# Two-layer transformer trunk: multi-branch mixer, dense and expert feed-forward blocks

A Trainium2 kernel in raw Bass, and a series of changes to it. Each change is traced through the code, then its result is given.

The kernel runs two layers on one NeuronCore; each has a mixer with attention, convolution and retention branches, followed by a dense feed-forward in the first layer and routed experts in the second. Weights stream by DMA into a three-slot ring, ACT copies each half tile to `w_hi`, the DVE forms the remainder `w_lo`, and the PE multiplies with both parts into PSUM. The expert part loops over a run-time number of items: it gathers tokens with a selection matrix, runs seven hidden blocks and scatters the result into `acc`. ACT and the DVE drain PSUM, and order between engines comes from explicit semaphores such as `landed`, `hi_done`, `lo_done` and `sub_used`. Chains of dependent instructions on one engine are ordered by `Chain.link`, which increments a semaphore and waits for it.

## The inputs

The reference program's inputs, by name, type and shape:

~~~text
x: float32 [1, 256, 1024]
w_in: float32 [2, 1024, 7960]
cmp_pos: float32 [2, 2, 32, 64]
cmp_w1: float32 [2, 2, 2048, 256]
cmp_b1: float32 [2, 2, 256]
cmp_w2: float32 [2, 2, 256, 64]
cmp_b2: float32 [2, 2, 64]
conv_w: float32 [2, 3, 512]
ret_gn_g: float32 [2, 512]
ret_gn_b: float32 [2, 512]
w_br: float32 [2, 3, 512, 1024]
w_out: float32 [2, 1024, 1024]
ln1_g: float32 [2, 1024]
ln1_b: float32 [2, 1024]
ln2_g: float32 [2, 1024]
ln2_b: float32 [2, 1024]
ffn_gate: float32 [1, 1024, 3584]
ffn_up: float32 [1, 1024, 3584]
ffn_down: float32 [1, 3584, 1024]
moe_router: float32 [1, 1024, 8]
moe_gate: float32 [1, 8, 1024, 3584]
moe_up: float32 [1, 8, 1024, 3584]
moe_down: float32 [1, 8, 3584, 1024]
~~~

## The kernel

This version passes the check below. Parts that the changes do not touch are left out, as marked.

~~~python
from contextlib import ExitStack
import numpy as np
import concourse.bass as bass
from concourse import mybir
F32 = mybir.dt.float32
F32R = mybir.dt.float32r
BF16 = mybir.dt.bfloat16
I32 = mybir.dt.int32
U32 = mybir.dt.uint32
ALU = mybir.AluOpType
ACT = mybir.ActivationFunctionType
AX_X = mybir.AxisListType.X
P = 128
D = 1024
T = 256
TT = T // P
L = 2
DK = D // P
WB = 512
DH = 64
NH = WB // DH
NG = 2
NR = NH // NG
CL, CS = 32, 16
NC = T // CS - 1
CH = 256
RH = 4
RD = WB // RH
FF = 3584
NB = FF // 512
NE = 8
NX = (2 * T) // (P + 1)
NI = NE + NX
EPS = 1e-5
ALPHA = (2.0 * L) ** 0.25
NEG = -1e30
assert T // 64 <= 16 and T <= 512
SUB = 2048
MIX = 46
FFN = 6 * NB
LAYER = MIX + FFN
MOE0 = LAYER + MIX
RING = 3
NTILES = (MOE0 + NE * FFN) // 2
ITEM_TILES = FFN // 2
PA = (0, 1)
SB = 2
TB = 4
YB = 6
MB = 7
ZM = 79
NORM_BANKS = (0, 1, 6, 7)
SCATTER = (MB, TB, TB + 1, YB)
UNITS = (["act"] * 2 + ["dve"] + ["act"] + ["dve"] + ["act"] + ["act"] * 2 + ["dve"] * 2 + ["dve"] * 2
         + ["dve"] * 4 + ["act"] * 2 + ["act"] * 2 + (["act"] * 2 + ["dve"] * 2) * 6)
NU = len(UNITS)
U_CONV_C, U_CONV_H, U_CONV_B, U_RQ, U_RK, U_RV, U_RG, U_BR = 6, 8, 10, 12, 14, 16, 18, 20
STEPS = []
# ... lines 59 to 61 left out
NS = len(STEPS)
STEP0 = 11
RET0 = STEP0 + 2 * NS + 1
GROUP_ENDS = [j for j, s in enumerate(STEPS) if s[0] == "full" and s[3] == 1]
BRANCH0 = 24
OUT0 = 42
FIRST_BRANCH, MID_BRANCH, LAST_BRANCH = 0, 1, 2
C_ID, C_DEC, C_COS, C_SIN, C_IOTA, C_IOTA8, C_TRI8, C_VALID = 0, 128, 1152, 1408, 1664, 1792, 1800, 1864
C_ONES = C_VALID + TT * NC
C_W = C_ONES + NC
B_ID, B_MASK, B_CMP, B_LT, B_ONE = 0, 128, 384, 384 + TT * NC, 512 + TT * NC
B_W = B_ONE + 128
S_POS, S_B1, S_W2K, S_W2V, S_B2K, S_CONV, S_GNG, S_GNB, S_B2V = 0, 256, 260, 516, 644, 645, 657, 661, 665
S_W = S_B2V + DH
def unit_count(u, who):
    return sum(w == who for w in UNITS[:u + 1])
def second_banks(j):
    return sum(k == "cmp" or qt == 1 for k, qt, _, _ in STEPS[:j + 1])
class Chain:
    def __init__(self, eng, sem):
        self.eng, self.sem, self.n = eng, sem, 0
    def mark(self, ins):
        ins.then_inc(self.sem, 1)
        self.n = self.n + 1
    def wait(self):
        self.eng.wait_ge(self.sem, self.n)
    def link(self, ins):
        self.mark(ins)
        self.wait()
def trunk(nc, wstream, x, consts, constb, small, ln, router, out):
    with ExitStack() as ctx:
        def sb(name, shape, dt=F32):
            return ctx.enter_context(nc.sbuf_tensor(name, shape, dt))
        def sem(name):
            return ctx.enter_context(nc.semaphore(name))
# ... lines 97 to 103 left out
        X = sb("X", [P, TT, D])
# ... lines 105 to 108 left out
        V = sb("V", [P, 2, TT, P])
# ... lines 110 to 118 left out
        G = sb("G", [P, 4, T])
# ... lines 120 to 142 left out
        PS = ctx.enter_context(nc.psum_tensor("PS", [P, 8, 512], F32))
# ... lines 144 to 208 left out
        def wait_landed(eng, sub):
            tile = sub // 2
            eng.wait_ge(landed[tile % RING], 16 * (tile // RING + 1))
        def raw_half(slot, half):
            return raw[:, slot, half * SUB:(half + 1) * SUB]
# ... lines 214 to 219 left out
            def tile(slot, src, index):
                sp.wait_ge(lo_done, 2 * index - 2 * RING + 2)
                sp.dma_start(raw[:, slot], src).then_inc(landed[slot], 16)
# ... lines 223 to 241 left out
        def _(pe):
            mm = nc.tensor.matmul
            def sub_ready(s):
                pe.wait_ge(lo_done, s + 1)
# ... lines 246 to 255 left out
            def tm_block(outs, slot, lhs, ks, cols, first, final):
                for bank, tok, c0 in outs:
                    o = PS[:, bank, :]
                    for n, k in enumerate(ks):
                        lh, ll = lhs(k, tok)
                        wh = w_hi[:, slot, n * cols + c0:n * cols + c0 + 512]
                        wl = w_lo[:, slot, n * cols + c0:n * cols + c0 + 512]
                        mm(o, lh, wh, start=(first and n == 0), stop=False)
                        mm(o, lh, wl, start=False, stop=False)
                        last = mm(o, ll, wh, start=False, stop=(final and n == len(ks) - 1))
                return last
# ... lines 267 to 277 left out
            def mixer(l):
                base = LAYER * l
                def unit_free(u):
                    if u >= 2:
                        w = UNITS[u - 2]
                        pe.wait_ge(act_free if w == "act" else dve_free,
                                   unit_count(NU - 1, w) * l + unit_count(u - 2, w))
                def proj(s, u):
                    sub_ready(base + s)
                    unit_free(u)
                    fm_unit(PA[u % 2], (base + s) % RING, (0,) if u == 5 else (0, 1), xT_hi, xT_lo, DK, 2 * P).then_inc(sub_used, 1)
                def compress(s):
                    kv, half = (s - 4) // 2, s % 2
# ... lines 291 to 297 left out
                        def z(a):
                            return a[:, kv * P + jj:kv * P + jj + 8 * (ZM - 1) + 1:8]
# ... lines 300 to 316 left out
                def hidden_to_features():
                    pe.wait_ge(hid_rdy, l + 1)
                    for n in range(4):
                        last = nc.tensor.transpose(PS[:, MB, n * ZM:(n + 1) * ZM], hid[0:ZM, n * P:(n + 1) * P],
                                                   ident[0:ZM, 0:ZM])
                    last.then_inc(ht_ps, 1)
# ... lines 323 to 334 left out
                one_row = cst[0:1, C_ONES:C_ONES + NC]
                def query(h, qt):
                    b = (h % 2) * DH
                    return qT[b:b + DH, h // 2, qt * P:(qt + 1) * P]
# ... lines 339 to 362 left out
                def transposes(j):
                    kind, qt, g, a = STEPS[j]
                    pe.wait_ge(prob_rdy, NS * l + j + 1)
                    if kind == "cmp":
                        for n in range(NH):
                            last = mm(PS[0:NC, TB + n // 4, (n % 4) * P:(n % 4 + 1) * P], cprob[:, n, :], ident,
                                      start=True, stop=True)
                    else:
                        for kb in range(qt + 1):
                            for r in range(NR):
                                last = nc.tensor.transpose(PS[:, TB + kb, r * P:(r + 1) * P],
                                                           prob[:, r, kb * P:(kb + 1) * P], ident)
                    last.then_inc(pt_ps, 1)
                def weighted(j):
                    kind, qt, g, a = STEPS[j]
                    n = NS * l + j + 1
                    pe.wait_ge(ptA_rdy, n)
                    pe.wait_ge(ptD_rdy, second_banks(NS - 1) * l + second_banks(j))
                    if kind == "cmp":
                        return
                    if a == 0:
                        pe.wait_ge(yA_lo, len(GROUP_ENDS) * l + sum(e < j for e in GROUP_ENDS))
                    for par in range(2):
                        o = PS[par * DH:(par + 1) * DH, YB, 0:2 * P]
                        for kb in range(qt + 1):
                            last = mm(o, V[:, a, kb, g * DH:(g + 1) * DH], probT[:, kb * 512 + par * 256:kb * 512 + (par + 1) * 256],
                                      start=(a == 0 and kb == 0), stop=False, skip_group_check=True)
                        if a == 1:
                            last = mm(o, Vc[:, g, :], cprobT[0:NC, (4 * par + 2 * g) * P:(4 * par + 2 * g + 2) * P], start=False,
                                      stop=True, skip_group_check=True)
                    last.then_inc(av_ps, 1)
                def ret_values(t):
                    if t == 0:
                        pe.wait_ge(act_free, unit_count(NU - 1, "act") * l + unit_count(U_RV + 1, "act"))
                    else:
                        pe.wait_ge(rv_rdy, TT * l + t)
                    for h in range(RH):
                        last = nc.tensor.transpose(PS[:, MB, h * P:(h + 1) * P], rvT[:, h, t * P:(t + 1) * P], ident)
                    last.then_inc(rvt_ps, 1)
                def ret_scores(h):
                    bank = SB + h % 2
                    if h >= 2:
                        pe.wait_ge(inn_rdy, RH * l + h - 1)
                    elif h == 0:
                        pe.wait_ge(rot_rdy, 4 * (l + 1))
                    mm(PS[:, bank, 0:T], rkT[:, h, 0:P], rqT[:, h, :], start=True, stop=True)
                    mm(PS[:, bank, T:T + P], rkT[:, h, P:T], rqT[:, h, P:T], start=True, stop=True).then_inc(rs_ps, 1)
# ... lines 410 to 418 left out
                def ret_to_features():
                    pe.wait_ge(on_rdy, l + 1)
                    for h in range(RH):
                        for t in range(TT):
                            last = nc.tensor.transpose(
                                PS[:, SB + h // 2, (h % 2) * T + t * P:(h % 2) * T + (t + 1) * P],
                                onorm[:, t, h * P:(h + 1) * P], ident)
                    last.then_inc(rt_ps, 1)
# ... lines 427 to 443 left out
                    def lhs(k, t):
                        c = (k + 4) % DK
                        return act_hi[:, c, t * P:(t + 1) * P], act_lo[:, c, t * P:(t + 1) * P]
# ... lines 447 to 494 left out
            def dense():
                f0 = MIX
                def up(b, s, which, first=False):
                    banks = (0, 1) if which == "gate" else (6, 7)
                    for n in range(2):
                        sub_ready(s + n)
                        if not first:
                            pe.wait_ge(silu_rdy if which == "gate" else hid_ff, b * 2 + (n - 1))
                        fm_unit(banks[n], (static[0] + n) % RING, (0, 1), xT_hi, xT_lo, DK,
                                2 * P).then_inc(sub_used, 1)
                    static[0] += 2
                def down(b, s, first, final):
                    for n in range(2):
                        sub_ready(s + n)
                        pe.wait_ge(hT_rdy, 2 * b + n + 1)
                        def lhs(k, t):
                            return act_hi[:, k, t * P:(t + 1) * P], act_lo[:, k, t * P:(t + 1) * P]
                        tm_block([(SB + 2 * t + c, t, 512 * c) for t in range(TT) for c in range(2)],
                                 (static[0] + n) % RING, lhs, (2 * n, 2 * n + 1), 1024, first and n == 0,
                                 final and n == 1).then_inc(sub_used, 1)
                    static[0] += 2
# ... lines 516 to 549 left out
            def gather(i):
                pe.wait_ge(pick_rdy, i + 1)
                for k in range(DK):
                    for t in range(TT):
                        last = mm(PS[:, TB + k // 4, (k % 4) * P:(k % 4 + 1) * P], X[:, t, k * P:(k + 1) * P],
                                  pick[:, t, :], start=(t == 0), stop=(t == TT - 1))
                    if k % 4 == 3:
                        last.then_inc(gather_ps, 1)
            def experts():
                pe.wait_ge(table_rdy, 1)
                n_items = pe.value_load(table[0:1, NX + 1:NX + 2], min_val=NE, max_val=NI)
                gather(0)
                def lhs_x(k, t):
                    return xe_hi[:, k, :], xe_lo[:, k, :]
                def lhs_h(k, t):
                    return hT_hi[:, k * P:(k + 1) * P], hT_lo[:, k * P:(k + 1) * P]
                def up_half(s, at, bank, n):
                    sub_ready(s)
                    tm_block([(bank, 0, 0)], at % RING, lhs_x, range(4 * n, 4 * n + 4), 512, n == 0,
                             n == 1).then_inc(sub_used, 1)
                def hidden_transposes(n):
                    pe.wait_ge(ehid_rdy, n + 1)
                    for c in range(4):
                        last = nc.tensor.transpose(PS[:, YB, c * P:(c + 1) * P], hidden_e[:, c * P:(c + 1) * P], ident)
                    last.then_inc(et_ps, 1)
                def up(n, s, at):
                    pe.wait_ge(ehid_rdy, n)
                    for h in range(2):
                        up_half(s + h, at + h, 1, h)
                def down(n, s, at, first, final):
                    pe.wait_ge(ehT_rdy, n + 1)
                    for h in range(2):
                        sub_ready(s + h)
                        tm_block([(SB + c, 0, 512 * c) for c in range(2)], (at + h) % RING, lhs_h,
                                 (2 * h, 2 * h + 1), 1024, first and h == 0, final and h == 1).then_inc(sub_used, 1)
                def body(n, s, at, first=False):
                    up(n, s, at)
                    pe.wait_ge(esilu_rdy, n + 1)
                    up_half(s + 2, at + 2, 0, 0)
                    hidden_transposes(n)
                    up_half(s + 3, at + 3, 0, 1)
                    down(n, s + 4, at + 4, first, False)
                with pe.Fori(0, n_items) as i:
                    s0 = i * FFN + MOE0
                    pe.wait_ge(xe_rdy, i * 2 + 2)
                    pe.wait_ge(esilu_rdy, i * NB)
                    up_half(s0, MOE0, 0, 0)
                    up_half(s0 + 1, MOE0 + 1, 0, 1)
                    pe.wait_ge(pickw_rdy, i + 1)
                    pe.wait_ge(acc_rdy, i * 4)
                    for t in range(TT):
                        last = nc.tensor.transpose(PS[:, MB, t * P:(t + 1) * P], pickw[:, t, :], ident)
                    last.then_inc(wt_ps, 1)
                    body(i * NB, s0 + 2, MOE0 + 2, True)
                    with pe.Fori(1, NB - 1) as b:
                        body(i * NB + b, s0 + b * 6 + 2, MOE0 + 2)
                    n = i * NB + (NB - 1)
                    up(n, s0 + (FFN - 4), MOE0 + 2)
                    gather(i + 1)
                    hidden_transposes(n)
                    down(n, s0 + (FFN - 2), MOE0 + 4, False, True)
                    pe.wait_ge(wt_rdy, i + 1)
                    pe.wait_ge(y_rdy, i + 1)
                    for n in range(4):
                        t, c = divmod(n, 2)
                        mm(PS[:, SCATTER[n], :], pickwT[:, t * P:(t + 1) * P],
                           y_e[:, c * 512:(c + 1) * 512], start=True, stop=True).then_inc(scat_ps, 1)
# ... lines 617 to 628 left out
        def _(act):
            activate = nc.scalar.activation
            chain = Chain(act, act_chain)
            def split(at, k=0):
                if at % 2 == 0:
                    act.wait_ge(landed[at // 2 % RING], (k + (at // 6 + 1)) * 16)
                if at >= RING:
                    act.wait_ge(sub_used, k * 6 + (at - RING + 1))
                activate(w_hi[:, at % RING], raw_half(at // 2 % RING, at % 2), ACT.Copy).then_inc(hi_done, 1)
            def norm(n):
                if n:
# ... lines 640 to 648 left out
            def load_norm(n):
                act.dma_start(lnp[:, :, :], ln[n - 1].partition_broadcast(P)).then_inc(lnp_in, 16)
            def mixer(l):
                base = LAYER * l
                def pa(u):
                    return PS[:, PA[u % 2], :].rearrange("p (c t) -> p c t", c=2)
                def after(s):
                    sub = OUT0 > s >= BRANCH0
                    if not (s in (0, 1, 2, 3, 7, 9, 10, 11, 15, 20, 21, 22, 23) or sub):
                        return
                    act.wait_ge(hi_done, base + s + RING)
                    act.wait_ge(sub_used, base + s + 1)
                    if s < 2:
                        activate(qT[:, 2 * s:2 * s + 2], pa(s), ACT.Copy).then_inc(act_free, 1)
                    elif s == 2:
                        for kv in range(2):
                            activate(zg_hi[:, 3 * kv + 2, :], sm[:, l, S_POS + kv * P:S_POS + (kv + 1) * P], ACT.Copy)
                        for g in range(NG):
                            for par in range(2):
                                last = activate(zg_hi[par * DH:(par + 1) * DH, g::3, :],
                                                pa(2)[g * DH:(g + 1) * DH, :, par::2], ACT.Copy)
                        last.then_inc(z_hi_rdy, 1)
                    elif s == 3:
                        for g in range(NG):
                            for half in range(2):
                                activate(kT[half * DH:(half + 1) * DH, 0, g, :], pa(3)[g * DH:(g + 1) * DH, 0, :],
                                         ACT.Copy)
                        activate(vT[:, 0, :], pa(3)[:, 1, :], ACT.Copy).then_inc(act_free, 1)
                    elif s == 9:
                        activate(ngT[:, :], pa(5)[0:3 * NH, 0, :], ACT.Tanh, scale=0.5).then_inc(act_free, 1)
                    elif s == 7:
                        activate(hid[0:ZM, :], PS[0:ZM, YB, :], ACT.Copy).then_inc(hid_rdy, 1)
                    elif s in (10, 11):
                        c = 2 * (s - 10)
# ... lines 683 to 705 left out
                def merged_hi(half):
                    for n in range(2):
                        act.wait_ge(m_rdy, 4 * l + 2 * half + n + 1)
                        c = 4 * half + 2 * n
                        s = (c + 4) % DK
                        activate(act_hi[:, s:s + 2], merged[:, c:c + 2], ACT.Copy, scale=0.5).then_inc(m_hi, 1)
                def exps(j):
                    kind, qt, g, a = STEPS[j]
                    act.wait_ge(max_rdy, NS * l + j + 1)
                    if kind == "cmp":
                        activate(cprob[:, :, :], cprob[:, :, :], ACT.Exp, scale=DH ** -0.5).then_inc(exp_rdy, 1)
                        return
                    if j:
# ... lines 719 to 724 left out
                def drain_transposes(j):
                    kind, qt, g, a = STEPS[j]
                    act.wait_ge(pt_ps, NS * l + j + 1)
                    if kind == "cmp":
                        activate(cprobT[0:NC, 0:512], PS[0:NC, TB, :], ACT.Copy).then_inc(ptA_rdy, 1)
                    else:
                        activate(probT[:, 0:512], PS[:, TB, :], ACT.Copy).then_inc(ptA_rdy, 1)
                def drain_group(j):
                    kind, qt, g, a = STEPS[j]
                    act.wait_ge(av_ps, 8 * l + sum(s[0] == "full" for s in STEPS[:j + 1]))
                    activate(act_hi[:, 4 + 2 * g:6 + 2 * g, qt * P:(qt + 1) * P],
                             PS[:, YB, 0:2 * P].rearrange("p (c t) -> p c t", c=2), ACT.Copy).then_inc(yA_hi, 1)
                def after_hidden():
                    act.wait_ge(hbias_rdy, l + 1)
                    for n in range(4):
                        off = ZM * n + 32 * (n // 2)
                        last = activate(hidT[:, n, :].rearrange("p (g c) -> p g c", g=NG),
                                        PS[:, MB, off:off + 32].rearrange("p (g c) -> p g c", g=NG)[:, :, 0:NC], ACT.Gelu_apprx_tanh,
                                        bias=hbias[:, n:n + 1])
                    last.then_inc(hidT_rdy, 1)
                for s in range(MIX):
# ... lines 746 to 763 left out
                    if s in (22, 24):
                        t = (s - 22) // 2
                        act.wait_ge(rvt_ps, TT * l + t + 1)
                        activate(rv[:, t, :], PS[:, MB, :], ACT.Copy).then_inc(rv_rdy, 1)
                    if s == RET0:
                        load_norm(2 * l + 1)
# ... lines 770 to 777 left out
            def dense():
                f0 = MIX
                def silu_half(b, s, n, first=False):
                    act.wait_ge(sub_used, s + 1)
                    if not first:
                        act.wait_ge(hid_ff, b * 2 + (n - 1))
                    activate(silu[:, 2 * n:2 * n + 2], PS[:, n, :].rearrange("p (c t) -> p c t", c=2),
                             ACT.Silu).then_inc(silu_rdy, 1)
                def hidden_half(b, n):
                    act.wait_ge(hid_ff, b * 2 + (n + 1))
                    activate(act_hi[:, 2 * n:2 * n + 2], hidden[:, 2 * n:2 * n + 2], ACT.Copy).then_inc(hT_hi_rdy, 1)
                def body(b, k, at):
                    for c in range(6):
                        if c < 2:
                            hidden_half(b, c)
                        elif c < 4:
                            silu_half(b + 1, k * 6 + (at + c), c - 2)
                        split(at + c + RING, k)
# ... lines 796 to 801 left out
                for c in range(4):
                    if c < 2:
                        hidden_half(NB - 1, c)
                    split(f0 + FFN - 4 + c + RING)
            def experts():
                act.wait_ge(table_rdy, 1)
                n_items = act.value_load(table[0:1, NX + 1:NX + 2], min_val=NE, max_val=NI)
                def gather(i):
                    for c in range(2):
                        act.wait_ge(gather_ps, i * 2 + (c + 1))
                        activate(xe_hi[:, 4 * c:4 * c + 4, :], PS[:, TB + c, :].rearrange("p (k t) -> p k t", k=4),
                                 ACT.Copy).then_inc(xe_hi_rdy, 1)
                def silu_block(n, s):
                    act.wait_ge(sub_used, s + 1)
                    act.wait_ge(ehid_rdy, n)
                    activate(silu_e, PS[:, 0, :], ACT.Silu).then_inc(esilu_rdy, 1)
                def hidden_block(n):
                    act.wait_ge(et_ps, n + 1)
                    activate(hT_hi, PS[:, YB, :], ACT.Copy).then_inc(ehT_hi, 1)
                def body(n, k, s):
                    for c in range(6):
                        if c == 3:
                            hidden_block(n)
                            silu_block(n + 1, s + c)
                        split(MOE0 + 2 + c + RING, k)
                gather(0)
                with act.Fori(0, n_items) as i:
                    s0 = i * FFN + MOE0
                    split(MOE0 + RING, i * NB)
                    silu_block(i * NB, s0 + 1)
                    split(MOE0 + 1 + RING, i * NB)
                    act.wait_ge(wt_ps, i + 1)
                    activate(pickwT, PS[:, MB, 0:T], ACT.Copy).then_inc(wt_rdy, 1)
                    body(i * NB, i * NB, s0 + 2)
                    with act.Fori(1, NB - 1) as b:
                        body(i * NB + b, i * NB + b, s0 + b * 6 + 2)
                    k = i * NB + (NB - 1)
                    split(MOE0 + 2 + RING, k)
                    split(MOE0 + 3 + RING, k)
                    gather(i + 1)
                    hidden_block(k)
                    split(MOE0 + 4 + RING, k)
                    split(MOE0 + 5 + RING, k)
                    act.wait_ge(sub_used, s0 + FFN)
                    activate(y_e, PS[:, SB:SB + 2, :].rearrange("p a c -> p (a c)"), ACT.Copy).then_inc(y_rdy, 1)
            act.dma_start(X[:, :, :], x.rearrange("(t p) d -> p t d", p=P)).then_inc(x_in, 16)
# ... lines 848 to 878 left out
        def _(dve):
            v = nc.vector
            chain = Chain(dve, dve_chain)
            def split(at, k=0):
                dve.wait_ge(hi_done, k * 6 + (at + 1))
                v.tensor_tensor(w_lo[:, at % RING], raw_half(at // 2 % RING, at % 2), w_hi[:, at % RING],
                                ALU.subtract).then_inc(lo_done, 1)
            def norm(n):
                if n:
                    if n < 4:
                        dve.wait_ge(sub_used, (MIX, LAYER, MOE0)[n - 1])
                        for t in range(TT):
                            for c in range(2):
# ... lines 892 to 919 left out
            def mixer(l):
                base = LAYER * l
                def pa(u):
                    return PS[:, PA[u % 2], :].rearrange("p (c t) -> p c t", c=2)
# ... lines 924 to 932 left out
                def rotary(dst, u):
                    cos = cosT.unsqueeze(1).broadcast_to([P, 2, T])
                    sin = sinT.unsqueeze(1).broadcast_to([P, 2, T])
                    v.tensor_tensor(dst, pa(u), cos, ALU.mult)
                    v.tensor_tensor(tmp[0:64], pa(u)[64:128], sin[64:128], ALU.mult)
                    v.tensor_tensor(tmp[64:128], pa(u)[0:64], sin[0:64], ALU.mult).then_inc(dve_free, 1)
                    dve.wait_ge(dve_free, unit_count(NU - 1, "dve") * l + unit_count(u, "dve"))
                    v.tensor_tensor(dst, dst, tmp[:, :, :], ALU.add).then_inc(rot_rdy, 1)
# ... lines 941 to 954 left out
                def after(s):
                    dve.wait_ge(lo_done, base + s + RING)
                    if s in (2, 8, 12, 13, 14, 15, 16, 17, 18, 19):
                        dve.wait_ge(sub_used, base + s + 1)
                    if s == 2:
                        dve.wait_ge(z_hi_rdy, l + 1)
# ... lines 961 to 995 left out
                    elif BRANCH0 <= s < OUT0:
# ... lines 997 to 1000 left out
                        for m in range(2):
# ... lines 1002 to 1004 left out
                            else:
                                dve.wait_ge(sub_used, base + s + 1)
                            dve.wait_ge(act_free, unit_count(NU - 1, "act") * l + unit_count(u - 2, "act"))
                            gated(u, b, 4 * half + 2 * m)
# ... lines 1009 to 1015 left out
                def maxima(j):
                    kind, qt, g, a = STEPS[j]
                    dve.wait_ge(s_ps, NS * l + j + 1)
                    if kind == "cmp":
                        s = PS[:, SB:SB + 2, 0:8 * NH].rearrange("p b (i n) -> p b i n", n=16)[:, :, :, 0:NC]
                        dve.wait_ge(pt_ps, NS * l + j)
                        top = stat[:, 0:NH].rearrange("p (b i) -> p b i", b=2)
                        chain.link(v.reduce_max(top, s, AX_X))
                        v.tensor_tensor(cprob[:, :, :].rearrange("p (b i) n -> p b i n", b=2), s,
                                        top.unsqueeze(3).broadcast_to([P, 2, NH // 2, NC]),
                                        ALU.subtract).then_inc(max_rdy, 1)
                        return
                    w = (qt + 1) * P
                    s = PS[:, SB:SB + 2, :].rearrange("p b (r k) -> p (b r) k", r=2)[:, :, 0:w]
                    chain.link(v.reduce_max(stat[:, 0:NR], s, AX_X))
                    v.tensor_scalar(stat[:, 8:8 + NR], stat[:, 0:NR], -DH ** -0.5, None,
                                    ALU.mult).then_inc(max_rdy, 1)
                def normalise(j):
                    kind, qt, g, a = STEPS[j]
                    dve.wait_ge(exp_rdy, NS * l + j + 1)
                    if j == 0:
                        dve.wait_ge(v_rdy, l + 1)
                    gates = gate[:, qt, :].rearrange("p (i par a) -> p par i a", par=2, a=3)
                    if kind == "cmp":
                        w = valid[:, qt, :].unsqueeze(1).broadcast_to([P, NH, NC])
                        chain.link(v.tensor_tensor(cprob[:, :, :], cprob[:, :, :], w, ALU.mult))
                        chain.link(v.reduce_sum(stat[:, 24:24 + NH], cprob[:, :, :], AX_X))
                        chain.link(v.tensor_scalar(stat[:, 24:24 + NH], stat[:, 24:24 + NH], 1e-30, None, ALU.max))
                        chain.link(v.reciprocal(stat[:, 32:32 + NH], stat[:, 24:24 + NH]))
                        chain.link(v.tensor_tensor(stat[:, 40:40 + NH].rearrange("p (b i) -> p b i", b=2),
                                                   stat[:, 32:32 + NH].rearrange("p (b i) -> p b i", b=2),
                                                   gates[:, :, :, 0], ALU.mult))
                        v.tensor_tensor(cprob[:, :, :], cprob[:, :, :],
                                        stat[:, 40:40 + NH].unsqueeze(2).broadcast_to([P, NH, NC]),
                                        ALU.mult).then_inc(prob_rdy, 1)
                        return
                    w = (qt + 1) * P
                    chain.link(v.reciprocal(stat[:, 32:32 + NR], stat[:, 16:16 + NR]))
                    chain.link(v.tensor_tensor(stat[:, 40:40 + NR].rearrange("p (b i) -> p b i", b=2),
                                               stat[:, 32:32 + NR].rearrange("p (b i) -> p b i", b=2),
                                               gates[:, :, 2 * g:2 * g + 2, 1 + a], ALU.mult))
                    v.tensor_tensor(prob[:, :, 0:w], prob[:, :, 0:w],
                                    stat[:, 40:40 + NR].unsqueeze(2).broadcast_to([P, NR, w]),
                                    ALU.mult).then_inc(prob_rdy, 1)
                def drain_transposes(j):
                    kind, qt, g, a = STEPS[j]
                    if kind != "cmp" and qt == 0:
                        return
                    dve.wait_ge(pt_ps, NS * l + j + 1)
                    if kind == "cmp":
                        v.tensor_copy(cprobT[0:NC, 512:1024], PS[0:NC, TB + 1, :]).then_inc(ptD_rdy, 1)
                    else:
                        v.tensor_copy(probT[:, 512:1024], PS[:, TB + 1, :]).then_inc(ptD_rdy, 1)
                def drain_group(j):
                    kind, qt, g, a = STEPS[j]
                    dve.wait_ge(yA_hi, len(GROUP_ENDS) * l + GROUP_ENDS.index(j) + 1)
                    at = (slice(None), slice(4 + 2 * g, 6 + 2 * g), slice(qt * P, (qt + 1) * P))
                    v.tensor_tensor(act_lo[at], PS[:, YB, 0:2 * P].rearrange("p (c t) -> p c t", c=2), act_hi[at],
                                    ALU.subtract).then_inc(yA_lo, 1)
                def decayed(h):
                    dve.wait_ge(rs_ps, RH * l + h + 1)
                    b = h % 2
                    if h >= 2:
                        dve.wait_ge(ra_ps, RH * l + h - 1)
                    v.tensor_tensor(inn[:, b, 0:T], PS[:, SB + b, 0:T], decay[:, h, :], ALU.mult)
                    v.tensor_tensor(inn[:, b, T:T + P], PS[:, SB + b, T:T + P], decay[:, h, 0:P],
                                    ALU.mult).then_inc(inn_rdy, 1)
                def group_norm():
# ... lines 1084 to 1091 left out
                    dve.wait_ge(gstd_rdy, l + 1)
                    chain.link(v.reciprocal(rstd[:, 0:8], rstd[:, 0:8]))
                    for n in range(8):
                        last = v.tensor_scalar(onorm[:, n // RH, (n % RH) * P:(n % RH + 1) * P], o[n], mv[:, n, 0:1],
                                               rstd[:, n:n + 1], ALU.subtract, ALU.mult)
                    last.then_inc(on_rdy, 1)
                def retained():
                    dve.wait_ge(tanh_rdy, l + 1)
                    chain.link(v.scalar_tensor_tensor(rkT, rkT, 1.0, rg[:, :, :], ALU.add, ALU.mult))
                    dve.wait_ge(rt_ps, l + 1)
                    for h in range(RH):
                        last = v.tensor_scalar(bufC[:, h, :], PS[:, SB + h // 2, (h % 2) * T:(h % 2 + 1) * T],
                                               sm[:, l, S_GNG + h:S_GNG + h + 1], sm[:, l, S_GNB + h:S_GNB + h + 1],
                                               ALU.mult, ALU.add)
                    chain.link(last)
                    v.scalar_tensor_tensor(bufC[:, :, :], bufC[:, :, :], 0.5, rkT, ALU.mult,
                                           ALU.mult).then_inc(yC_rdy, 1)
                    dve.wait_ge(yC_hi, l + 1)
                    v.tensor_tensor(act_lo[:, 0:4], bufC[:, :, :], act_hi[:, 0:4], ALU.subtract).then_inc(yC_lo, 1)
                for s in range(MIX):
                    after(s)
                    if s == 8:
                        dve.wait_ge(ht_ps, l + 1)
                        for kv in range(2):
                            o = PS[:, MB, 2 * ZM * kv:2 * ZM * (kv + 1)].rearrange("p (c n) -> p c n", c=2)
                            last = v.tensor_tensor(hbias[:, 2 * kv:2 * kv + 2], o[:, :, 32 * (kv + 1)],
                                                   sm[:, l, S_B1 + 2 * kv:S_B1 + 2 * kv + 2], ALU.add)
                        last.then_inc(hbias_rdy, 1)
                    if s == 9:
                        dve.wait_ge(w2_ps, l + 1)
                        v.tensor_scalar(kcT[:, :, :].rearrange("p g n -> p (g n)"), PS[:, MB, 0:NG * NC],
                                        sm[:, l, S_B2K:S_B2K + 1], None, ALU.add)
                        v.tensor_copy(Vc[:, :, :].rearrange("p g c -> p (g c)"),
                                      PS[0:NC, MB, 64:64 + NG * DH]).then_inc(kc_rdy, 1)
                    split(base + s + RING)
                    if STEP0 - 1 <= s < STEP0 + 2 * NS:
                        j, late = divmod(s + 1 - STEP0, 2)
# ... lines 1129 to 1146 left out
            def dense():
# ... lines 1148 to 1156 left out
                def body(b, k, at):
                    for c in range(6):
                        if c < 2:
                            hidden_half(b, k * 6 + (at + c), c)
                        split(at + c + RING, k)
# ... lines 1162 to 1166 left out
                for c in range(4):
                    if c < 2:
                        hidden_half(NB - 1, f0 + FFN - 4 + c, c)
                    split(f0 + FFN - 4 + c + RING)
            def routing():
                def at(a, n, k):
                    return route[:, a:a + n * k].rearrange("p (n k) -> p n k", n=n)
                lg, mx, ix, m1, m2, ch = (at(16 * n, TT, NE) for n in range(6))
                link = chain.link
                dve.wait_ge(wr_hi_rdy, 1)
                v.tensor_tensor(wr_lo, wr, wr_hi, ALU.subtract).then_inc(wr_rdy, 1)
                link(v.tensor_scalar(acc, X[:, :, :], ALPHA, None, ALU.mult))
                link(v.memset(items[:, :, NI, :], -1.0))
                dve.wait_ge(log2_ps, 1)
                link(v.tensor_copy(lg, PS[:, 1, 0:TT * NE].rearrange("p (n k) -> p n k", n=TT)))
                for t in range(TT):
                    last = v.max(mx[:, t, :], lg[:, t, :])
                link(last)
                for t in range(TT):
                    last = v.max_index(idx8[:, t, :], mx[:, t, :], lg[:, t, :])
                link(last)
                link(v.tensor_copy(ix, idx8[:, :, :]))
                io = iota8.unsqueeze(1).broadcast_to([P, TT, NE])
                def wide(a):
                    return a.broadcast_to([P, TT, NE])
# ... lines 1192 to 1197 left out
                e, s, p1, p2 = (route[:, a:a + 2] for a in (96, 100, 102, 104))
                link(v.tensor_scalar(s, e, 1.0, None, ALU.add))
                link(v.reciprocal(p1, s))
                link(v.tensor_tensor(p2, e, p1, ALU.mult))
# ... lines 1202 to 1232 left out
                v.tensor_copy(table[0:1, NX:NX + 1], count[0:1, :])
                v.tensor_scalar(table[0:1, NX + 1:NX + 2], count[0:1, :], float(NE), None,
                                ALU.add).then_inc(table_rdy, 1)
                dve.wait_ge(table_rdy, 1)
            def experts():
                n_items = dve.value_load(table[0:1, NX + 1:NX + 2], min_val=NE, max_val=NI)
                def picks(i):
                    for t in range(TT):
                        last = v.tensor_scalar(pick[:, t, :], iota, items[:, t, bass.ds(i, 1), 0], None, ALU.is_equal)
                    last.then_inc(pick_rdy, 1)
                def gather(i):
                    for c in range(2):
                        dve.wait_ge(xe_hi_rdy, i * 2 + (c + 1))
                        v.tensor_tensor(xe_lo[:, 4 * c:4 * c + 4, :], PS[:, TB + c, :].rearrange("p (k t) -> p k t", k=4),
                                        xe_hi[:, 4 * c:4 * c + 4, :], ALU.subtract).then_inc(xe_rdy, 1)
                def hidden_block(n, s):
                    dve.wait_ge(sub_used, s + 1)
                    dve.wait_ge(esilu_rdy, n + 1)
                    dve.wait_ge(et_ps, n)
                    v.tensor_tensor(hidden_e, PS[:, 1, :], silu_e, ALU.mult).then_inc(ehid_rdy, 1)
                def lower(n):
                    dve.wait_ge(ehT_hi, n + 1)
                    v.tensor_tensor(hT_lo, PS[:, YB, :], hT_hi, ALU.subtract).then_inc(ehT_rdy, 1)
                def body(n, k, s):
                    for c in range(6):
                        if c == 1:
                            hidden_block(n, s + 1)
                        if c == 3:
                            lower(n)
                        split(MOE0 + 2 + c + RING, k)
                picks(0)
                gather(0)
                with dve.Fori(0, n_items) as i:
                    s0 = i * FFN + MOE0
                    dve.wait_ge(wt_ps, i)
                    for t in range(TT):
                        last = v.tensor_scalar(pickw[:, t, :], iota, items[:, t, bass.ds(i, 1), 0],
                                               items[:, t, bass.ds(i, 1), 1], ALU.is_equal, ALU.mult)
                    last.then_inc(pickw_rdy, 1)
                    dve.wait_ge(gather_ps, i * 2 + 2)
                    picks(i + 1)
                    split(MOE0 + RING, i * NB)
                    split(MOE0 + 1 + RING, i * NB)
                    body(i * NB, i * NB, s0 + 2)
                    with dve.Fori(1, NB - 1) as b:
                        body(i * NB + b, i * NB + b, s0 + b * 6 + 2)
                    k = i * NB + (NB - 1)
                    split(MOE0 + 2 + RING, k)
                    hidden_block(k, s0 + (FFN - 3))
                    split(MOE0 + 3 + RING, k)
                    gather(i + 1)
                    lower(k)
                    split(MOE0 + 4 + RING, k)
                    split(MOE0 + 5 + RING, k)
                    for n in range(4):
                        t, c = divmod(n, 2)
                        dve.wait_ge(scat_ps, i * 4 + (n + 1))
                        o = acc[:, t, c * 512:(c + 1) * 512]
                        if n == 0:
                            dve.wait_ge(acc_rdy, i * 4)
                        v.tensor_tensor(o, o, PS[:, SCATTER[n], :], ALU.add).then_inc(acc_rdy, 1)
                dve.wait_ge(acc_rdy, n_items * 4)
            v.memset(bufB[:, :, 0:2], 0.0)
            v.memset(eps[:, :], EPS).then_inc(const_rdy, 1)
            dve.wait_ge(const_in, 48)
            v.tensor_copy(cb[:, :], cstf).then_inc(const_rdy, 1)
            for s in range(RING):
                split(s)
            norm(0)
            mixer(0)
            norm(1)
# ... lines 1304 to 1311 left out
    def rows(w, k):
        return w.reshape(k, P, -1).transpose(1, 0, 2)
    def cut(w, k):
        w = rows(w, k)
        n = w.shape[2] // 256
        return w.reshape(P, k, n, 256).transpose(2, 0, 1, 3).reshape(n, P, SUB)
# ... lines 1318 to 1355 left out
    def wide(w):
        return rows(w, DK).reshape(P, DK, NB, 512).transpose(2, 0, 1, 3).reshape(NB, P, 2 * SUB)
# ... lines 1358 to 1392 left out
def constants():
# ... lines 1394 to 1404 left out
    c[:, C_COS:C_COS + T] = np.tile(np.cos(ang), (2, 1))
# ... lines 1406 to 1420 left out
def kernel(**inputs):
# ... lines 1422 to 1430 left out
    aps = [nc.dram_tensor(n, v.shape, F32, kind="ExternalInput").ap() for n, v in arrays.items()]
    out = nc.dram_tensor("out", (T, D), F32, kind="ExternalOutput").ap()
# ... lines 1433 to 1436 left out
~~~

## The check

Each version is built for the chip and then run in the instruction-level simulator with its race detector on. The run must end, and the outputs must be finite and agree with the reference within bounds. A version can fail by a data race (a PSUM bank conflict among them), a semaphore race, a deadlock, NaN or inf, wrong values, a read of memory that it has not written, or a refusal by the build. The simulator fills memory that was never written with NaN and refuses most reads of bytes that still belong to an earlier tile.

## Change 1, to the kernel above

~~~diff
--- before.py
+++ after.py
@@ -1035,25 +1035,22 @@
                     dve.wait_ge(exp_rdy, NS * l + j + 1)
                     if j == 0:
                         dve.wait_ge(v_rdy, l + 1)
-                    gates = gate[:, qt, :].rearrange("p (i par a) -> p par i a", par=2, a=3)
+                    gates = gate[:, qt, :].rearrange("p (h a) -> p h a", h=NH)
                     if kind == "cmp":
                         w = valid[:, qt, :].unsqueeze(1).broadcast_to([P, NH, NC])
                         chain.link(v.tensor_tensor(cprob[:, :, :], cprob[:, :, :], w, ALU.mult))
                         chain.link(v.reduce_sum(stat[:, 24:24 + NH], cprob[:, :, :], AX_X))
                         chain.link(v.tensor_scalar(stat[:, 24:24 + NH], stat[:, 24:24 + NH], 1e-30, None, ALU.max))
                         chain.link(v.reciprocal(stat[:, 32:32 + NH], stat[:, 24:24 + NH]))
-                        chain.link(v.tensor_tensor(stat[:, 40:40 + NH].rearrange("p (b i) -> p b i", b=2),
-                                                   stat[:, 32:32 + NH].rearrange("p (b i) -> p b i", b=2),
-                                                   gates[:, :, :, 0], ALU.mult))
+                        chain.link(v.tensor_tensor(stat[:, 40:40 + NH], stat[:, 32:32 + NH], gates[:, :, 0], ALU.mult))
                         v.tensor_tensor(cprob[:, :, :], cprob[:, :, :],
                                         stat[:, 40:40 + NH].unsqueeze(2).broadcast_to([P, NH, NC]),
                                         ALU.mult).then_inc(prob_rdy, 1)
                         return
                     w = (qt + 1) * P
                     chain.link(v.reciprocal(stat[:, 32:32 + NR], stat[:, 16:16 + NR]))
-                    chain.link(v.tensor_tensor(stat[:, 40:40 + NR].rearrange("p (b i) -> p b i", b=2),
-                                               stat[:, 32:32 + NR].rearrange("p (b i) -> p b i", b=2),
-                                               gates[:, :, 2 * g:2 * g + 2, 1 + a], ALU.mult))
+                    chain.link(v.tensor_tensor(stat[:, 40:40 + NR], stat[:, 32:32 + NR],
+                                               gates[:, NR * g:NR * g + NR, 1 + a], ALU.mult))
                     v.tensor_tensor(prob[:, :, 0:w], prob[:, :, 0:w],
                                     stat[:, 40:40 + NR].unsqueeze(2).broadcast_to([P, NR, w]),
                                     ALU.mult).then_inc(prob_rdy, 1)
@@ -1113,8 +1110,8 @@
                     if s == 8:
                         dve.wait_ge(ht_ps, l + 1)
                         for kv in range(2):
-                            o = PS[:, MB, 2 * ZM * kv:2 * ZM * (kv + 1)].rearrange("p (c n) -> p c n", c=2)
-                            last = v.tensor_tensor(hbias[:, 2 * kv:2 * kv + 2], o[:, :, 32 * (kv + 1)],
+                            o = PS[:, MB, 150 * kv:150 * kv + 150].rearrange("p (c n) -> p c n", c=2)
+                            last = v.tensor_tensor(hbias[:, 2 * kv:2 * kv + 2], o[:, :, 30 * (kv + 1)],
                                                    sm[:, l, S_B1 + 2 * kv:S_B1 + 2 * kv + 2], ALU.add)
                         last.then_inc(hbias_rdy, 1)
                     if s == 9:
~~~

The change has `normalise` take the `gate` columns in plain head order instead of the parity-split order, and moves the `PS` columns of bank `MB` that feed `hbias` to a stride of 75 and offsets of 30 and 60. Two things are to be checked: whether each gate multiplies the head that holds the same slot in `prob` and `cprob`, and whether `hbias` reads the columns `hidden_to_features` wrote for it.

`weighted` multiplies `probT` slots 2·par and 2·par + 1 into partition half `par` of bank `YB`, and `drain_group` copies the two blocks to chunks `4 + 2 * g` and the next. `query` keeps head h in half h % 2 of chunk h // 2, so slot 2·par + i carries head 4g + 2i + par. The new pattern gives slot r the gate of head 4g + r. Slots 1 and 2 hold heads 4g + 2 and 4g + 1, so each is scaled by the other's gate. In `cprob`, slot 4·par + i holds head 2i + par, and only slots 0 and 7 keep their own gate.

`hidden_to_features` writes block n at columns 79n to 79n + 78. `S_POS` fills `zg_hi` slots 2 and 5, which `z` reaches at rows 32 and 64, so the bias columns are 32, 111, 222 and 301. The new view reads 30, 105, 210 and 285. Column 30 is a hidden value that `after_hidden` itself reads.

All these columns are written, so the numbers stay finite. The wrong `hbias` comes first, at `s == 8`; the wrong gates follow, and both reach the output.

Verdict: it gives wrong values.

Result: the version gave wrong values.

~~~text
output 0 (1, 256, 1024): relative error 8.969e-02 (under 2e-2 is asked for); farthest at (0, 179, 263): -1.3190515041351318 for 3.270406723022461
~~~

## Change 2, to the kernel above

~~~diff
--- before.py
+++ after.py
@@ -572,8 +572,7 @@
                     for c in range(4):
                         last = nc.tensor.transpose(PS[:, YB, c * P:(c + 1) * P], hidden_e[:, c * P:(c + 1) * P], ident)
                     last.then_inc(et_ps, 1)
-                def up(n, s, at):
-                    pe.wait_ge(ehid_rdy, n)
+                def up(s, at):
                     for h in range(2):
                         up_half(s + h, at + h, 1, h)
                 def down(n, s, at, first, final):
@@ -583,7 +582,7 @@
                         tm_block([(SB + c, 0, 512 * c) for c in range(2)], (at + h) % RING, lhs_h,
                                  (2 * h, 2 * h + 1), 1024, first and h == 0, final and h == 1).then_inc(sub_used, 1)
                 def body(n, s, at, first=False):
-                    up(n, s, at)
+                    up(s, at)
                     pe.wait_ge(esilu_rdy, n + 1)
                     up_half(s + 2, at + 2, 0, 0)
                     hidden_transposes(n)
@@ -592,11 +591,10 @@
                 with pe.Fori(0, n_items) as i:
                     s0 = i * FFN + MOE0
                     pe.wait_ge(xe_rdy, i * 2 + 2)
-                    pe.wait_ge(esilu_rdy, i * NB)
                     up_half(s0, MOE0, 0, 0)
                     up_half(s0 + 1, MOE0 + 1, 0, 1)
                     pe.wait_ge(pickw_rdy, i + 1)
-                    pe.wait_ge(acc_rdy, i * 4)
+                    pe.wait_ge(acc_rdy, i * 4 + 1)
                     for t in range(TT):
                         last = nc.tensor.transpose(PS[:, MB, t * P:(t + 1) * P], pickw[:, t, :], ident)
                     last.then_inc(wt_ps, 1)
@@ -604,7 +602,7 @@
                     with pe.Fori(1, NB - 1) as b:
                         body(i * NB + b, s0 + b * 6 + 2, MOE0 + 2)
                     n = i * NB + (NB - 1)
-                    up(n, s0 + (FFN - 4), MOE0 + 2)
+                    up(s0 + (FFN - 4), MOE0 + 2)
                     gather(i + 1)
                     hidden_transposes(n)
                     down(n, s0 + (FFN - 2), MOE0 + 4, False, True)
@@ -813,7 +811,6 @@
                                  ACT.Copy).then_inc(xe_hi_rdy, 1)
                 def silu_block(n, s):
                     act.wait_ge(sub_used, s + 1)
-                    act.wait_ge(ehid_rdy, n)
                     activate(silu_e, PS[:, 0, :], ACT.Silu).then_inc(esilu_rdy, 1)
                 def hidden_block(n):
                     act.wait_ge(et_ps, n + 1)
@@ -1175,7 +1172,7 @@
                 link = chain.link
                 dve.wait_ge(wr_hi_rdy, 1)
                 v.tensor_tensor(wr_lo, wr, wr_hi, ALU.subtract).then_inc(wr_rdy, 1)
-                link(v.tensor_scalar(acc, X[:, :, :], ALPHA, None, ALU.mult))
+                v.tensor_scalar(acc, X[:, :, :], ALPHA, None, ALU.mult).then_inc(acc_rdy, 1)
                 link(v.memset(items[:, :, NI, :], -1.0))
                 dve.wait_ge(log2_ps, 1)
                 link(v.tensor_copy(lg, PS[:, 1, 0:TT * NE].rearrange("p (n k) -> p n k", n=TT)))
@@ -1248,7 +1245,6 @@
                 def hidden_block(n, s):
                     dve.wait_ge(sub_used, s + 1)
                     dve.wait_ge(esilu_rdy, n + 1)
-                    dve.wait_ge(et_ps, n)
                     v.tensor_tensor(hidden_e, PS[:, 1, :], silu_e, ALU.mult).then_inc(ehid_rdy, 1)
                 def lower(n):
                     dve.wait_ge(ehT_hi, n + 1)
@@ -1264,7 +1260,6 @@
                 gather(0)
                 with dve.Fori(0, n_items) as i:
                     s0 = i * FFN + MOE0
-                    dve.wait_ge(wt_ps, i)
                     for t in range(TT):
                         last = v.tensor_scalar(pickw[:, t, :], iota, items[:, t, bass.ds(i, 1), 0],
                                                items[:, t, bass.ds(i, 1), 1], ALU.is_equal, ALU.mult)
@@ -1289,9 +1284,9 @@
                         dve.wait_ge(scat_ps, i * 4 + (n + 1))
                         o = acc[:, t, c * 512:(c + 1) * 512]
                         if n == 0:
-                            dve.wait_ge(acc_rdy, i * 4)
+                            dve.wait_ge(acc_rdy, i * 4 + 1)
                         v.tensor_tensor(o, o, PS[:, SCATTER[n], :], ALU.add).then_inc(acc_rdy, 1)
-                dve.wait_ge(acc_rdy, n_items * 4)
+                dve.wait_ge(acc_rdy, n_items * 4 + 1)
             v.memset(bufB[:, :, 0:2], 0.0)
             v.memset(eps[:, :], EPS).then_inc(const_rdy, 1)
             dve.wait_ge(const_in, 48)
~~~

The change removes five waits from the expert code and has the scaling of `acc` increment `acc_rdy` instead of the chain, with the shown `acc_rdy` waits raised by one. Two things are to be checked: whether the remaining waits order every rewrite of `silu_e`, `hidden_e`, `pickw` and `PS` banks 0 and 1 after its last reader, and whether every `acc_rdy` threshold matches the increments made before it.

`hidden_block(n)` waits `esilu_rdy` at n + 1, reads bank 1 and `silu_e`, and increments `ehid_rdy`. `hidden_transposes(n)` waits for that count, and the next `up` and the next item's first bank 0 `up_half` follow it on the PE; within an item, bank 0 keeps its `esilu_rdy` wait. ACT's `hidden_block(n)` waits `et_ps` at n + 1 before `silu_block(n + 1, ...)` rewrites `silu_e`. The DVE's `lower(n - 1)` waits `ehT_hi` at n, behind that `et_ps`, before `hidden_e` is rewritten. For `pickw`, the DVE ends item i − 1 behind `scat_ps` at 4i. Those scatters follow the `pickw` transposes, and the Trainium skill ("TensorE: Matmul & The Clock Gate") states that matmuls complete in program order.

The scaling adds 1 to `acc_rdy` and each item adds 4, so 4i + 1 stand after i items. Item 0's PE wait needs only the scaling, issued in `routing` before any scatter. The DVE wait at `n == 0` puts the adds behind the scaling and all earlier adds, and the closing `n_items * 4 + 1` equals the total.

Verdict: it passes the check.

Result: the version passed the check.

## Change 3, to the kernel above

This one passes the check and is taken as given; a later change starts from it.

~~~diff
--- before.py
+++ after.py
@@ -656,7 +656,6 @@
                     sub = OUT0 > s >= BRANCH0
                     if not (s in (0, 1, 2, 3, 7, 9, 10, 11, 15, 20, 21, 22, 23) or sub):
                         return
-                    act.wait_ge(hi_done, base + s + RING)
                     act.wait_ge(sub_used, base + s + 1)
                     if s < 2:
                         activate(qT[:, 2 * s:2 * s + 2], pa(s), ACT.Copy).then_inc(act_free, 1)
~~~

## Change 4, on top of change 3

~~~diff
--- before.py
+++ after.py
@@ -384,11 +384,14 @@
                         pe.wait_ge(yA_lo, len(GROUP_ENDS) * l + sum(e < j for e in GROUP_ENDS))
                     for par in range(2):
                         o = PS[par * DH:(par + 1) * DH, YB, 0:2 * P]
+                        def heads(x):
+                            return x.rearrange("p (r q) -> p r q", r=NR)[:, par::2, :]
+                        srcs = [probT[:, 0:512], probT[:, 512:1024]]
                         for kb in range(qt + 1):
-                            last = mm(o, V[:, a, kb, g * DH:(g + 1) * DH], probT[:, kb * 512 + par * 256:kb * 512 + (par + 1) * 256],
+                            last = mm(o, V[:, a, kb, g * DH:(g + 1) * DH], heads(srcs[kb]),
                                       start=(a == 0 and kb == 0), stop=False, skip_group_check=True)
                         if a == 1:
-                            last = mm(o, Vc[:, g, :], cprobT[0:NC, (4 * par + 2 * g) * P:(4 * par + 2 * g + 2) * P], start=False,
+                            last = mm(o, Vc[:, g, :], heads(cprobT[0:NC, g * 512:(g + 1) * 512]), start=False,
                                       stop=True, skip_group_check=True)
                     last.then_inc(av_ps, 1)
                 def ret_values(t):
~~~

The change makes `weighted` take its moving operands from `probT` and `cprobT` as every second 128-column head block, through `heads`, instead of as one contiguous 256-column range. Two things are to be checked: whether blocks `par` and `par + 2` of `probT` hold the heads meant for output half `par`, and whether columns `g * 512` to `(g + 1) * 512` of `cprobT` hold the heads of group `g`.

`transposes` puts `prob[:, r, ...]` at columns `r * P` of bank `TB + kb`, and the drains copy each bank unchanged, so block r of `probT` is slot r. `normalise` multiplies slot 2·par + i by the gate at `par` and 2g + i, so slots 0 to 3 hold heads 4g, 4g + 2, 4g + 1 and 4g + 3. Output half `par` takes the heads of that parity, as `query` places them. `par::2` sends slots 0 and 2, heads 4g and 4g + 1, to half 0, and slots 1 and 3, heads 4g + 2 and 4g + 3, to half 1. Heads 4g + 1 and 4g + 2 change places.

In `cprob`, slot 4·par + i holds head 2i + par. Columns 0 to 511 of `cprobT` are slots 0 to 3, heads 0, 2, 4, 6; the other 512 hold heads 1, 3, 5, 7. `g * 512` therefore selects a parity, not a group. For g = 0 the halves receive heads 0, 4 and 2, 6 where 0, 2 and 1, 3 belong, and heads 4 and 6 meet `Vc` of group 0.

Each operand still has 256 columns and every wait is unchanged, so the attention features are finite and wrong.

Verdict: it gives wrong values.

Result: the version gave wrong values.

~~~text
output 0 (1, 256, 1024): relative error 8.649e-02 (under 2e-2 is asked for); farthest at (0, 203, 992): 8.171966552734375 for 3.4471757411956787
~~~

## Change 5, to the kernel above

~~~diff
--- before.py
+++ after.py
@@ -596,7 +596,7 @@
                     up_half(s0, MOE0, 0, 0)
                     up_half(s0 + 1, MOE0 + 1, 0, 1)
                     pe.wait_ge(pickw_rdy, i + 1)
-                    pe.wait_ge(acc_rdy, i * 4)
+                    pe.wait_ge(acc_rdy, i * 4 + 1)
                     for t in range(TT):
                         last = nc.tensor.transpose(PS[:, MB, t * P:(t + 1) * P], pickw[:, t, :], ident)
                     last.then_inc(wt_ps, 1)
~~~

The change raises by one the `acc_rdy` count for which the PE waits, in each iteration of `experts`, before it transposes `pickw` into bank `MB`. Two things are to be checked: whether `acc_rdy` can reach `i * 4 + 1` without any PE instruction that follows the wait, and whether the transposes write bank `MB` only after the previous item's scatter result there has been added into `acc`.

The only printed increment of `acc_rdy` is the DVE's `v.tensor_tensor(o, o, PS[:, SCATTER[n], :], ALU.add).then_inc(acc_rdy, 1)`, four per item, each behind `scat_ps`. The scaling of `acc` goes through `link` and counts on the chain. Item i therefore starts with 4i increments, and item 0 has 0 where the wait asks for 1. The missing one is item 0's own first add, which needs `scat_ps` at 1 from the matmuls that close the same PE iteration, behind this wait.

With the PE held, the `pickw` transposes never run and `wt_ps` stays 0. ACT finishes `split(MOE0 + 1 + RING, i * NB)`, sub 138 with `MOE0` = 134, leaving `hi_done` at 139, and waits `wt_ps` at 1. The DVE's `body` starts with the split of sub 139, which needs `hi_done` at 140, so it never reaches the adds. PE waits for DVE, DVE for ACT, ACT for PE.

Bank `MB` is `SCATTER[0]`. The previous item's add from it is increment 4i − 3, so the raised count would order the transposes after it, but item 0 already stops the kernel.

Verdict: it deadlocks.

Result: the version deadlocked.

~~~text
DeadlockException: Deadlock detected!
simulate(): machine quiescent with 11 timeline(s) still parked — deadlock:
  Core 0: DVE waits for ACT, ACT waits for PE, PE waits for DVE.
  The program has branches, so an instruction said to be still to come may never run.
  Core 0: DVE is stuck at I-8606 (TensorTensor, kernel.py:884): hi_done (Sem103) is 139 and must be >= 140. ACT I-7096 (Activation, kernel.py:637) adds 1 on each pass of its loop, and ACT is stuck in that loop at I-7116; 17 more instructions would add to it.
  Core 0: ACT is stuck at I-7116 (Activation, kernel.py:834): wt_ps (Sem178) is 0 and must be >= 1. PE I-5919 (Matmult, kernel.py:601) would add 1, but comes 1 instruction after I-5918, where PE is stuck.
[cut]
~~~
